# A change to a kernel

A Trainium2 kernel in Tile. Each change is traced through the code before it is run; then its result is given, and at the end why.

## The inputs

From the reference program:

~~~python
D_MODEL = 1024
BATCH = 1
SEQ = 512
DEPTH = 1
CTX_LEN = 256
GRID_W = 64
W_BRANCH = D_MODEL
N_BRANCH = 3
LRU_BLOCKS = 8
LRU_BW = W_BRANCH // LRU_BLOCKS
LRU_C = 8.0
CONV_W = 4
DIFF_HEAD_DIM = 64
DIFF_V_DIM = 2 * DIFF_HEAD_DIM
DIFF_HEADS = W_BRANCH // DIFF_V_DIM
SGU_GROUPS = 8
CHUNK = 128
Q_BLOCK = 128
ROPE_BASE = 10000.0
LN_EPS = 1e-5
RMS_EPS = 1e-5
D_IN = 9 * W_BRANCH + N_BRANCH * D_MODEL
SPLIT_POINTS = tuple(W_BRANCH * i for i in range(1, 10))
f32 = jnp.float32
kernel_name = "hybrid_rglru_diffattn_sgu_diffusion_block"
_first_inputs = setup_inputs
_narrow_inputs = setup_inputs
~~~

The reference program's inputs, by name, type and shape:

~~~text
x: float32 [1, 512, 1024]
c: float32 [1, 1024]
ctx: float32 [1, 256, 1024]
c_ctx: float32 [1024]
w_ada: float32 [1, 1024, 3072]
b_ada: float32 [1, 3072]
w_in: float32 [1, 1024, 12288]
b_in: float32 [1, 12288]
conv_w: float32 [1, 4, 1024]
conv_b: float32 [1, 1024]
lru_wa: float32 [1, 2, 8, 128, 128]
lru_ba: float32 [1, 2, 1024]
lru_wx: float32 [1, 2, 8, 128, 128]
lru_bx: float32 [1, 2, 1024]
lru_lambda: float32 [1, 2, 1024]
diff_lambda: float32 [1, 4, 64]
diff_norm_g: float32 [1, 128]
sgu_ln_g: float32 [1, 1024]
sgu_ln_b: float32 [1, 1024]
sgu_w: float32 [1, 8, 128, 128]
sgu_b: float32 [1, 8, 128]
w_branch: float32 [1, 3, 1024, 1024]
w_out: float32 [1, 1024, 1024]
ln_g: float32 [1, 1024]
ln_b: float32 [1, 1024]
~~~

## The kernel

This version passes the check below.

~~~python
from contextlib import ExitStack
import numpy as np
import concourse.bass as bass
import concourse.tile as tile
from concourse import mybir
from concourse.masks import make_identity
from concourse._compat import with_exitstack
F32 = mybir.dt.float32
F32R = mybir.dt.float32r
AF = mybir.ActivationFunctionType
ALU = mybir.AluOpType
PSUM = bass.MemoryType.PSUM
P = 128
D = 1024
KT = 8
T = 512
TC = 256
TA = T + TC
H = 8
CW = 256
ALPHA = 2.0 ** 0.25
EPS = 1e-5
@with_exitstack
def block_kernel(ctx, tc, x, c, cctx_in, c_ctx, w_ada, b_ada, w_in, b_in, conv_w, conv_b,
                 lru_wa, lru_ba, lru_wx, lru_bx, lru_lambda, diff_lambda, diff_norm_g,
                 sgu_ln_g, sgu_ln_b, sgu_w, sgu_b, w_branch, w_out, ln_g, ln_b,
                 rope_c, rope_s, out):
    nc = tc.nc
    V, S, G, PE = nc.vector, nc.scalar, nc.gpsimd, nc.tensor
    def f(ap):
        return ap.bitcast(F32)
    ctx.enter_context(tc.manual_schedule(engines={nc.tensor.engine}))
    cp = ctx.enter_context(tc.tile_pool(name="cp", bufs=1))
    gp = ctx.enter_context(tc.tile_pool(name="gp", bufs=1))
    wp = ctx.enter_context(tc.tile_pool(name="wp", bufs=2))
    acc = ctx.enter_context(tc.tile_pool(name="acc", bufs=2, space=PSUM))
    big = ctx.enter_context(tc.tile_pool(name="big", bufs=3, space=PSUM))
    def acc_t(name):
        return acc.tile([P, 512], F32, tag="acc", name=name)
    def big_t(name):
        return big.tile([P, 1024], F32, tag="big", name=name)
    def split(dst_h, dst_l, src):
        S.copy(dst_h, src)
        V.tensor_tensor(dst_l, src, f(dst_h), ALU.subtract)
    def mm3(ps, A, B, asl, bsl, first=True, last=True):
        n = len(asl)
        for i in range(n):
            ah, al = A[0][asl[i]], A[1][asl[i]]
            bh, bl = B[0][bsl[i]], B[1][bsl[i]]
            PE.matmul(ps, ah, bh, start=(first and i == 0), stop=False)
            PE.matmul(ps, ah, bl, start=False, stop=False)
            PE.matmul(ps, al, bh, start=False, stop=(last and i == n - 1))
    def proj_cm(ps, W, X, n0, n1, ks=range(KT)):
        mm3(ps, W, X, [np.s_[:, k, :] for k in ks], [np.s_[:, k, n0:n1] for k in ks],
            0 in ks, KT - 1 in ks)
    def proj_tm(ps, X, tt, W, ks=range(KT)):
        mm3(ps, X, W, [np.s_[:, k, tt * P:(tt + 1) * P] for k in ks],
            [np.s_[:, k, :] for k in ks], 0 in ks, KT - 1 in ks)
    reqs, pieces, raws, parts = [], [], {}, {}
    state = {"dma": 0, "conv": 0, "use": 0, "alloc": 0, "lo": G}
    def want(kind, src, c0):
        i = len(reqs)
        reqs.append((kind, src, c0, 1 if kind == "cm" else 2))
        pieces.extend([(i, 0)] if kind == "cm" else [(i, 0), (i, 1)])
    def w_dma():
        if state["dma"] >= len(pieces):
            return
        i, part = pieces[state["dma"]]
        kind, src, c0, _ = reqs[i]
        if kind == "cm":
            raw = wp.tile([P, KT, P], F32, tag="raw", bufs=3, name=f"raw{i}")
            nc.sync.dma_start(raw, src[:, c0:c0 + P].rearrange("(k p) c -> p k c", p=P))
        else:
            raw = wp.tile([P, KT // 2, CW], F32, tag="raw", bufs=3, name=f"raw{i}_{part}")
            nc.sync.dma_start(raw, src[part * 512:part * 512 + 512, c0:c0 + CW]
                              .rearrange("(k p) c -> p k c", p=P))
        raws[state["dma"]] = raw
        state["dma"] += 1
    def w_conv():
        j = state["conv"]
        i, part = pieces[j]
        kind = reqs[i][0]
        if kind == "cm":
            t = wp.tile([P, 2, KT, P], F32R, tag="w", bufs=4, name=f"w{i}")
            parts[i] = (t[:, 0], t[:, 1])
            h, l = parts[i]
        else:
            if part == 0:
                parts[i] = tuple(wp.tile([P, KT, CW], F32R, tag="w", bufs=4, name=f"w{i}{n}")
                                 for n in "hl")
            h, l = (t[:, 4 * part:4 * part + 4] for t in parts[i])
        if part == 0:
            state["alloc"] += reqs[i][3]
        S.copy(h, raws[j])
        state["lo"].tensor_tensor(l, raws[j], f(h), ALU.subtract)
        state["conv"] += 1
        w_dma()
    def pump(n=1):
        for _ in range(n):
            if state["conv"] >= len(pieces):
                return
            i, part = pieces[state["conv"]]
            held = sum(r[3] for r in reqs[:max(state["use"] - 1, 0)])
            if part == 0 and state["alloc"] + reqs[i][3] - held > 4:
                return
            w_conv()
    def w_next():
        i = state["use"]
        state["use"] += 1
        while state["conv"] < len(pieces) and pieces[state["conv"]][0] <= i:
            w_conv()
        return parts[i]
    win = w_in[0]
    def want_qk(h):
        want("cm", win, 3 * D + h * P)
        want("cm", win, 2 * D + h * P)
    def want_v(p):
        want("tm", win, 4 * D + p * CW)
    def want_gb(h):
        want("cm", win, 5 * D + h * P)
    plan = [("gb", 0, 0), ("gb", 1, 0), ("qk", 2, 3), ("v", 1, 5.5), ("qk", 3, 7), ("qk", 4, 11),
            ("v", 2, 13.5), ("qk", 5, 15), ("qk", 6, 19), ("v", 3, 21.5), ("qk", 7, 23), ("gb", 2, 0),
            ("gb", 3, 0), ("gb", 4, 0), ("gb", 5, 0), ("gb", 6, 31), ("gb", 7, 32)]
    want_qk(0)
    want_qk(1)
    want_v(0)
    for kind, i, _ in plan:
        {"qk": want_qk, "v": want_v, "gb": want_gb}[kind](i)
    want("cm", win, 0)
    for g in range(8):
        if g < 7:
            want("cm", win, (g + 1) * P)
        want("cm", win, 10 * D + g * P)
        want("cm", w_branch[0, 1], g * P)
    for g in range(8):
        want("cm", win, D + g * P)
    for j in range(4):
        want("tm", win, 7 * D + j * CW)
    for g in range(8):
        want("cm", win, 9 * D + g * P)
        want("cm", w_branch[0, 0], g * P)
    for j in range(4):
        want("tm", win, 6 * D + j * CW)
    for g in range(8):
        want("cm", win, 8 * D + g * P)
    for g in range(8):
        want("cm", win, 11 * D + g * P)
    for g in range(8):
        want("cm", w_branch[0, 2], g * P)
    for j in range(4):
        want("tm", w_out[0], j * CW)
    ident = cp.tile([P, P], F32, name="ident")
    make_identity(nc, ident)
    ones = cp.tile([P, P], F32, name="ones")
    V.memset(ones, 1.0 / P)
    epst = cp.tile([P, 1], F32, name="epst")
    V.memset(epst, EPS)
    tiny = cp.tile([P, 1], F32, name="tiny")
    V.memset(tiny, 2.0 ** -100)
    sc16 = cp.tile([P, 16], F32, name="sc16")
    colA = cp.tile([P, P], F32, name="colA")
    colB = cp.tile([P, P], F32, name="colB")
    colC = cp.tile([P, P], F32, name="colC")
    mods = cp.tile([P, 4, KT], F32, name="mods")
    gcol = cp.tile([P, 1], F32, name="gcol")
    nlam = cp.tile([P, 1], F32, name="nlam")
    lam1 = cp.tile([P, 1], F32, name="lam1")
    vbias = cp.tile([P, 8], F32, name="vbias")
    n8sp = cp.tile([P, 16], F32, name="n8sp")
    p8sp = cp.tile([P, 16], F32, name="p8sp")
    xh = gp.tile([P, 2, KT, T], F32R, tag="x", name="xhl")
    X = (xh[:, 0], xh[:, 1])
    chl = gp.tile([P, 2, KT, TC], F32R, tag="c", name="chl")
    C = (chl[:, 0], chl[:, 1])
    def bcol(t):
        return colC[:, t:t + 1]
    pre = {}
    with tc.tile_pool(name="hd", bufs=1) as hd:
        xtok = hd.tile([P, 4, D], F32, name="xtok")
        ctok = hd.tile([P, 2, D], F32, name="ctok")
        rowA = hd.tile([P, P], F32, name="rowA")
        V.memset(rowA, 0.0)
        nc.sync.dma_start(rowA[0:8, :], c[0].rearrange("(k p) -> k p", p=P))
        nc.sync.dma_start(rowA[8:16, :], c_ctx.rearrange("(k p) -> k p", p=P))
        nc.sync.dma_start(rowA[16:40, :], b_ada[0].rearrange("(k p) -> k p", p=P))
        w32 = hd.tile([P, KT, 32], F32, name="w32")
        V.memset(w32, 0.0)
        rowB = hd.tile([P, P], F32, name="rowB")
        rowC = hd.tile([P, P], F32, name="rowC")
        V.memset(rowB, 0.0)
        V.memset(rowC, 0.0)
        dl = hd.tile([P, 4, 64], F32, name="dl")
        adaw = {}
        def load_ada(r):
            for c0 in (256 * r, 1024 + 256 * r):
                adaw[c0] = hd.tile([P, KT, 256], F32, tag="ada", bufs=6, name=f"ada{c0}")
            n = KT // 2 if r == 0 else KT
            for k0 in range(0, KT, n):
                for c0 in (256 * r, 1024 + 256 * r):
                    nc.sync.dma_start(adaw[c0][:, k0:k0 + n],
                                      w_ada[0][k0 * P:(k0 + n) * P, c0:c0 + 256]
                                      .rearrange("(k p) c -> p k c", p=P))
        def load_x(r):
            cs = slice(256 * r, 256 * r + 256)
            nc.sync.dma_start(xtok[:, :, cs], x[0].rearrange("(t p) d -> p t d", p=P)[:, :, cs])
        def load_c(r):
            cs = slice(256 * r, 256 * r + 256)
            nc.sync.dma_start(ctok[:, :, cs],
                              cctx_in[0].rearrange("(t p) d -> p t d", p=P)[:, :, cs])
        load_x(0)
        load_ada(0)
        w_dma()
        w_dma()
        load_c(0)
        load_x(1)
        load_ada(1)
        w_dma()
        w_conv()
        w_conv()
        load_c(1)
        load_x(2)
        load_ada(2)
        load_c(2)
        load_x(3)
        load_c(3)
        tb = big_t("tcolA")
        PE.transpose(tb[:, 0:P], rowA, ident)
        V.tensor_copy(colA, tb[:, 0:P])
        sg = hd.tile([P, 16], F32, name="sg16")
        S.activation(sg, colA[:, 0:16], AF.Sigmoid)
        V.tensor_tensor(sc16, sg, colA[:, 0:16], ALU.mult)
        V.tensor_copy(w32[:, :, 0], sc16[:, 0:8])
        V.tensor_copy(w32[:, :, 1], sc16[:, 8:16])
        adas = {}
        def ada_mm(r):
            ps = acc_t(f"ada{r}")
            for k in range(KT):
                for j in range(4):
                    c0 = 256 * r + (1024 if j >= 2 else 0)
                    PE.matmul(ps[32 * j:32 * j + 32, 0:P], w32[:, k, :],
                              adaw[c0][:, k, (j % 2) * P:(j % 2) * P + P],
                              start=(k == 0), stop=(k == KT - 1), tile_position=(0, 32 * j))
            sb = hd.tile([P, P], F32, tag="adas", bufs=2, name=f"adas{r}")
            V.tensor_copy(sb, ps[:, 0:P])
            adas[r] = sb
        def ada_cols(r):
            tp = acc_t(f"adat{r}")
            PE.transpose(tp[:, 0:P], adas[r], ident)
            tv = tp[:, 0:P].rearrange("p (t j i) -> p t j i", t=2, j=2)
            for i in range(2):
                for sc in range(2):
                    o = 16 + 8 * sc + 2 * r
                    V.scalar_tensor_tensor(mods[:, 2 * i + sc, 2 * r:2 * r + 2], tv[:, sc, :, i],
                                           float(sc), colA[:, o:o + 2], op0=ALU.add, op1=ALU.add)
        def to_cm(r, i):
            tok, n = ((xtok, T), (ctok, TC))[i]
            tps = [big_t(f"x{i}_0")] if r == 0 else [acc_t(f"x{i}_{r}{j}") for j in range(2 - i)]
            pss = []
            for j in range(2):
                k = 2 * r + j
                ps = tps[j][:, 0:n] if len(tps) == 2 else tps[0][:, j * n:j * n + n]
                for tt in range(n // P):
                    PE.transpose(ps[:, tt * P:(tt + 1) * P], tok[:, tt, k * P:(k + 1) * P], ident)
                pss.append(ps)
            return pss
        def modulate(r, i, pss):
            dst, n = ((xh, T), (chl, TC))[i]
            for j in range(2):
                k = 2 * r + j
                xm = hd.tile([P, n], F32, tag=f"xm{i}", bufs=2, name=f"xm{i}_{k}")
                V.tensor_scalar(xm, pss[j], mods[:, 2 * i + 1, k:k + 1], mods[:, 2 * i, k:k + 1],
                                op0=ALU.mult, op1=ALU.add)
                S.copy(dst[:, 0, k, :], xm)
                (V if i == 0 else G).tensor_tensor(dst[:, 1, k, :], xm, f(dst[:, 0, k, :]),
                                                   ALU.subtract)
        x0 = to_cm(0, 0)
        ada_mm(0)
        ada_cols(0)
        load_ada(3)
        bi = b_in[0].rearrange("(k p) -> k p", p=P)
        nc.sync.dma_start(rowC[0:96, :], bi)
        nc.sync.dma_start(rowB[104:105, :], diff_norm_g)
        nc.sync.dma_start(dl, diff_lambda[0].rearrange("r d -> (r d)").partition_broadcast(P))
        nc.sync.dma_start(rowB[72:88, :], lru_lambda[0].rearrange("d (k p) -> (d k) p", p=P))
        nc.sync.dma_start(rowB[0:32, :], conv_w[0].rearrange("j (k p) -> (j k) p", p=P))
        nc.sync.dma_start(rowB[32:40, :], conv_b[0].rearrange("(k p) -> k p", p=P))
        nc.sync.dma_start(rowB[40:56, :], lru_ba[0].rearrange("d (k p) -> (d k) p", p=P))
        nc.sync.dma_start(rowB[56:72, :], lru_bx[0].rearrange("d (k p) -> (d k) p", p=P))
        nc.sync.dma_start(rowB[88:96, :], sgu_b[0])
        modulate(0, 0, x0)
        modulate(0, 1, to_cm(0, 1))
        state["use"] = 4
        bks = [big_t(f"pre{i}") for i in range(3)]
        for h in range(2):
            pre["k", h], pre["q", h] = bks[h][:, 0:512], bks[h][:, 512:1024]
            pre["kc", h] = bks[2][:, 512 * h:512 * h + TC]
        for r in range(4):
            ks = range(2 * r, 2 * r + 2)
            proj_cm(pre["k", 0], parts[0], X, 0, T, ks)
            proj_cm(pre["q", 0], parts[1], X, 0, T, ks)
            if r == 3:
                proj_cm(pre["kc", 0], parts[0], C, 0, TC, ks)
            else:
                ada_mm(r + 1)
            if r == 0:
                w_conv()
                w_conv()
            proj_cm(pre["k", 1], parts[2], X, 0, T, ks)
            if r < 3:
                ada_cols(r + 1)
                modulate(r + 1, 0, to_cm(r + 1, 0))
            proj_cm(pre["q", 1], parts[3], X, 0, T, ks)
            if r < 3:
                modulate(r + 1, 1, to_cm(r + 1, 1))
            if r < 3:
                proj_cm(pre["kc", 0], parts[0], C, 0, TC, ks)
            proj_cm(pre["kc", 1], parts[2], C, 0, TC, ks)
        w_conv()
        w_conv()
        tb = acc_t("tcolB")
        PE.transpose(tb[:, 0:P], rowC, ident)
        PE.transpose(tb[:, P:2 * P], rowB, ident)
        V.tensor_copy(colC, tb[:, 0:P])
        V.tensor_copy(colB, tb[:, P:2 * P])
        pr = hd.tile([P, 2, 64], F32, name="pr")
        V.tensor_tensor(pr, dl[:, 0:4:2, :], dl[:, 1:4:2, :], ALU.mult)
        l2 = hd.tile([P, 2], F32, name="l2")
        V.tensor_reduce(l2, pr, mybir.AxisListType.X, ALU.add)
        e2 = hd.tile([P, 2], F32, name="e2")
        S.preload_act_table_set("natural_log_exp_and_others")
        S.activation(e2, l2, AF.Exp)
        V.scalar_tensor_tensor(nlam, e2[:, 1:2], -(0.8 - 0.6), e2[:, 0:1], op0=ALU.add,
                               op1=ALU.subtract)
        V.tensor_scalar(lam1, nlam, 1.0, None, op0=ALU.add)
        V.tensor_scalar(vbias, colC[:, 32:40], lam1, None, op0=ALU.mult)
        V.tensor_scalar(gcol, colB[:, 104:105], 1.0 - (0.8 - 0.6), None, op0=ALU.mult)
    sp16 = {n: cp.tile([P, 16], F32, name="sp" + n) for n in ("ab", "mx", "y", "z", "z2", "q")}
    def softplus():
        lam = colB[:, 72:88]
        ab, mx, y, z, z2, q = (sp16[n] for n in ("ab", "mx", "y", "z", "z2", "q"))
        ops = [lambda: V.tensor_scalar(ab, lam, -1.0, None, op0=ALU.mult),
               lambda: V.tensor_scalar(mx, ab, 0.0, None, op0=ALU.max),
               lambda: V.tensor_tensor(ab, ab, lam, ALU.max),
               lambda: S.activation(y, ab, AF.Exp, scale=-1.0),
               lambda: V.tensor_scalar(z, y, 2.0, None, op0=ALU.add),
               lambda: V.reciprocal(z, z),
               lambda: V.tensor_tensor(z, z, y, ALU.mult),
               lambda: V.tensor_tensor(z2, z, z, ALU.mult),
               lambda: V.memset(q, 2.0 / 19)]
        for n in range(17, 0, -2):
            ops.append(lambda: V.tensor_tensor(q, q, z2, ALU.mult))
            ops.append(lambda n=n: V.tensor_scalar(q, q, 2.0 / n, None, op0=ALU.add))
        ops += [lambda: V.tensor_tensor(q, q, z, ALU.mult),
                lambda: V.tensor_tensor(q, q, mx, ALU.add),
                lambda: V.tensor_scalar(p8sp, q, 8.0, None, op0=ALU.mult),
                lambda: V.tensor_scalar(n8sp, q, -8.0, None, op0=ALU.mult)]
        for fn in ops:
            chore(0.08, "softplus", fn)
    ob = gp.tile([P, H, T], F32, tag="h", name="ob")
    shmask = [(i + 16) % 32 for i in range(32)]
    at = tc.alloc_tile_pool(name="at", bufs=1, reuse_waits="tile")
    ropc = at.tile([P, T], F32, name="ropc")
    rops = at.tile([P, T], F32, name="rops")
    nc.sync.dma_start(ropc, rope_c)
    nc.sync.dma_start(rops, rope_s)
    vhl, qds, kds, sbs = {}, {}, {}, {}
    chores = []
    def chore(cost, tag, fn):
        chores.append((cost, tag, fn))
    turn = [None]
    def drain(budget):
        while chores and budget > 0:
            tags = []
            for _, t, _ in chores:
                if t not in tags:
                    tags.append(t)
            tag = tags[1] if len(tags) > 1 and turn[0] == tags[0] else tags[0]
            j = next(j for j, ch in enumerate(chores) if ch[1] == tag)
            cost, turn[0], fn = chores.pop(j)
            budget -= cost
            fn()
    def drain_tag(tag):
        while any(t == tag for _, t, _ in chores):
            drain(0.01)
    zq = []
    def z_evac(ps, b, name):
        if name in ("k1", "q1"):
            z = ob[:, 6 + (name == "q1"), :]
            S.activation(z, ps, AF.Identity, bias=b)
            return z
        if len(zq) >= 2:
            drain_tag(zq.pop(0))
        z = at.tile([P, T], F32, tag="z", bufs=2, name="z" + name)
        S.activation(z, ps, AF.Identity, bias=b)
        zq.append(name)
        return z
    def rope(z, name):
        t = {}
        def c0():
            t[0] = at.tile([P, T], F32, tag="t1", bufs=2, name="t1" + name)
            V.stream_shuffle(t[0], z, shmask)
            G.tensor_tensor(z, z, ropc, ALU.mult)
        chore(0.6, name, c0)
        chore(0.6, name, lambda: V.tensor_tensor(t[0], t[0], rops, ALU.mult))
        chore(0.6, name, lambda: V.tensor_tensor(z, z, t[0], ALU.add))
    def q_evac(h, ps):
        n = f"q{h}"
        z = z_evac(ps, bcol(16 + h), n)
        rope(z, n)
        qd = at.tile([P, 4, T], F32R, tag="qd", bufs=2, name="qd" + n)
        qds[h] = qd
        def hi():
            for m in range(2):
                a = slice(64 * m, 64 * m + 64)
                if h < 2:
                    S.mul(qd[a, 2 * m, :], z[a], 0.125)
                else:
                    V.tensor_scalar(qd[a, 2 * m, :], z[a], 0.125, None, op0=ALU.mult)
        def fin(m):
            a, b = slice(64 * m, 64 * m + 64), slice(64 - 64 * m, 128 - 64 * m)
            V.scalar_tensor_tensor(qd[a, 2 * m + 1, :], z[a], 0.125, f(qd[a, 2 * m, :]),
                                   op0=ALU.mult, op1=ALU.subtract)
            G.dma_start(qd[b, 2 * m:2 * m + 2, :], qd[a, 2 * m:2 * m + 2, :])
        chore(0.7, n, hi)
        chore(0.6, n, lambda: fin(0))
        chore(0.6, n, lambda: fin(1))
    def k_split(n, kd, z, sl):
        def hi():
            for m in range(2):
                a = slice(64 * m, 64 * m + 64)
                if n[1:] in "01":
                    S.copy(kd[a, m, sl], z[a])
                else:
                    V.tensor_copy(kd[a, m, sl], z[a])
        def lo(m):
            a, b = slice(64 * m, 64 * m + 64), slice(64 - 64 * m, 128 - 64 * m)
            V.tensor_tensor(kd[b, m, sl], z[a], f(kd[a, m, sl]), ALU.subtract)
        w = (sl.stop - sl.start) / 960
        chore(w + 0.15, n, hi)
        chore(w + 0.07, n, lambda: lo(0))
        chore(w + 0.07, n, lambda: lo(1))
    def k_evac(h, ps):
        n = f"k{h}"
        z = z_evac(ps, bcol(24 + h), n)
        rope(z, n)
        kds[h] = at.tile([P, 2, TA], F32R, tag="kd", bufs=2, name="kd" + n)
        k_split(n, kds[h], z, slice(0, T))
    def kc_evac(h, ps):
        drain_tag(f"c{h - 1}")
        zc = at.tile([P, TC], F32, tag="zc", bufs=1, name=f"zc{h}")
        S.activation(zc, ps, AF.Identity, bias=bcol(24 + h))
        k_split(f"c{h}", kds[h], zc, slice(T, TA))
    def v_alloc(p):
        for h in (2 * p, 2 * p + 1):
            vhl[h] = (at.tile([P, 6, P], F32R, tag="vh", bufs=3, name=f"vh{h}"),
                      at.tile([P, 6, P], F32R, tag="vl", bufs=3, name=f"vl{h}"))
    def v_evac(p, tt, ps):
        for hh in range(2):
            vh, vl = vhl[2 * p + hh]
            split(vh[:, tt, :], vl[:, tt, :], ps[:, hh * P:(hh + 1) * P])
    def v_group(p, W, tt):
        if p == 0 and 2 <= tt < 5:
            ps = big_t(f"v{p}_{tt}")
        else:
            ps = acc_t(f"v{p}_{tt}")
        if tt < 4:
            proj_tm(ps[:, 0:CW], X, tt, W)
        else:
            proj_tm(ps[:, 0:CW], C, tt - 4, W)
        pump()
        v_evac(p, tt, ps[:, 0:CW])
    def ob_gate(h):
        G.tensor_tensor(ob[:, h, :], ob[:, h, :], sbs[h], ALU.mult)
    done = set()
    def units(kind, i):
        W = {}
        if kind == "qk":
            def u0():
                W[0] = w_next()
                ps = acc_t(f"k{i}")
                proj_cm(ps, W[0], X, 0, T)
                pump()
                k_evac(i, ps)
            def u1():
                ps = acc_t(f"kc{i}")
                proj_cm(ps[:, 0:TC], W[0], C, 0, TC)
                pump()
                kc_evac(i, ps[:, 0:TC])
            def u2():
                ps = acc_t(f"q{i}")
                proj_cm(ps, w_next(), X, 0, T)
                pump()
                q_evac(i, ps)
            return [(5.2, u0), (2.6, u1), (5.2, u2)]
        if kind == "v":
            def mk(tt):
                def u():
                    if tt == 0:
                        vhl["w", i] = w_next()
                        v_alloc(i)
                    v_group(i, vhl["w", i], tt)
                return u
            return [(2.6, mk(tt)) for tt in range(6)]
        def u():
            ps = acc_t(f"gb{i}")
            proj_cm(ps, w_next(), X, 0, T)
            pump()
            sg = at.tile([P, T], F32, tag="sg", bufs=3, name=f"sgb{i}")
            S.activation(sg, ps, AF.Sigmoid, bias=bcol(40 + i))
            V.scalar_tensor_tensor(sg, ps, bcol(40 + i), sg, op0=ALU.add, op1=ALU.mult)
            sbs[i] = sg
            if i in done:
                ob_gate(i)
            S.preload_act_table_set("natural_log_exp_and_others")
        return [(5.2, u)]
    for h in range(2):
        k_evac(h, pre["k", h])
        q_evac(h, pre["q", h])
        kc_evac(h, pre["kc", h])
        if h == 0:
            drain(3)
    state["lo"] = G
    for _, u in units("v", 0):
        u()
        drain(2.0)
    es, sms, wts = {}, {}, {}
    def scores(i):
        h, qt = divmod(i, 4)
        for t in (f"q{h}", f"k{h}", f"c{h}"):
            drain_tag(t)
        qs = slice(qt * P, (qt + 1) * P)
        sps = []
        for m in range(2):
            sp = big_t(f"s{i}_{m}")
            for sl in (slice(0, 512), slice(512, TA)):
                for j in range(2):
                    PE.matmul(sp[:, sl], qds[h][:, 2 * m + j, qs], kds[h][:, m, sl],
                              start=(j == 0), stop=(j == 1))
            sps.append(sp)
        return sps
    def softmax(i, sps):
        sm = at.tile([P, 2], F32, tag="sm", bufs=2, name=f"sm{i}")
        mxn = at.tile([P, 2], F32, tag="mxn", bufs=2, name=f"mxn{i}")
        es[i] = []
        for m in range(2):
            V.tensor_reduce(mxn[:, m:m + 1], sps[m][:, 0:TA], mybir.AxisListType.X, ALU.max,
                            negate=True)
            e = sps[1][:, 0:TA]
            if m == 0:
                e = at.tile([P, TA], F32, tag="e0", bufs=2, name=f"e0_{i}")
            S.activation(e, sps[m][:, 0:TA], AF.Exp, bias=mxn[:, m:m + 1], accum_out=sm[:, m:m + 1])
            es[i].append(e)
        V.reciprocal(sm[:, 0:1], sm[:, 0:1])
        S.mul(es[i][0], es[i][0], sm[:, 0:1])
        sms[i] = sm
    def combine(i):
        sm, (e0, e1) = sms[i], es[i]
        V.reciprocal(sm[:, 1:2], sm[:, 1:2])
        V.tensor_tensor(sm[:, 1:2], sm[:, 1:2], nlam, ALU.mult)
        V.scalar_tensor_tensor(e0, e1, sm[:, 1:2], e0, op0=ALU.mult, op1=ALU.add)
    def transp(i):
        tp = big_t(f"t{i}")
        for kt in range(6):
            PE.transpose(tp[:, kt * P:(kt + 1) * P], es[i][0][:, kt * P:(kt + 1) * P], ident)
        return tp
    def wt_split(i, tp):
        h, qt = divmod(i, 4)
        if qt == 0:
            wts[h] = (at.tile([P, 6, T], F32R, tag="wth", name=f"wth{h}"),
                      at.tile([P, 6, T], F32R, tag="wtl", name=f"wtl{h}"))
        qs = slice(qt * P, (qt + 1) * P)
        split(wts[h][0][:, :, qs], wts[h][1][:, :, qs],
              tp[:, 0:TA].rearrange("p (k q) -> p k q", k=6))
    def values(h):
        ps = acc_t(f"o{h}")
        ix = [np.s_[:, kt, :] for kt in range(6)]
        mm3(ps, vhl[h], wts[h], ix, ix)
        sq = at.tile([P, T], F32, tag="sg", bufs=3, name=f"sq{h}")
        S.activation(sq, ps, AF.Square, bias=vbias[:, h:h + 1])
        V.tensor_scalar(ob[:, h, :], ps, vbias[:, h:h + 1], gcol, op0=ALU.add, op1=ALU.mult)
        return sq
    def rms(h, sq):
        pm = acc_t(f"ms{h}")
        PE.matmul(pm, ones, sq, start=True, stop=True)
        S.activation(sq, pm, AF.Ln, bias=epst)
        S.activation(sq, sq, AF.Exp, scale=-0.5)
        G.tensor_tensor(ob[:, h, :], ob[:, h, :], sq, ALU.mult)
        done.add(h)
        if h in sbs:
            ob_gate(h)
    def after_scores(i, sqs):
        h, qt = divmod(i, 4)
        if qt == 0 and h > 0:
            sqs.append((h - 1, values(h - 1)))
        wt_split(i, transp(i))
    def finish(sqs):
        while sqs:
            rms(*sqs.pop(0))
    sqs = []
    todo = [(t, e, u) for kind, j, e in plan for t, u in units(kind, j)]
    pace, spent = 6.0, 0.0
    todo.pop(0)[2]()
    for i in range(4 * H):
        softmax(i, scores(i))
        drain(1.6)
        combine(i)
        spent = max(spent, pace * (i - 0.5))
        n = 0
        while n == 0 or (todo and spent < pace * (i + 1) - 2.5 and i + 0.5 >= todo[0][1]):
            if todo and i + 0.5 * (n > 0) >= todo[0][1]:
                t, _, u = todo.pop(0)
                spent += t
                u()
            if n == 0:
                if i > 0:
                    after_scores(i - 1, sqs)
                drain(2.5)
            else:
                finish(sqs)
                drain(1.0)
            n += 1
        finish(sqs)
        if i == 20:
            softplus()
        pump()
    drain(99)
    while len(todo) > 1:
        todo.pop(0)[2]()
    after_scores(31, sqs)
    todo.pop(0)[2]()
    sqs.append((7, values(7)))
    ps0 = acc_t("xa0")
    W = w_next()
    proj_cm(ps0, W, X, 0, T)
    pump()
    finish(sqs)
    ps1 = acc_t("xac0")
    proj_cm(ps1[:, 0:TC], W, C, 0, TC)
    at.release()
    g2 = ctx.enter_context(tc.tile_pool(name="g2", bufs=1, reuse_waits="tile"))
    hs = g2.tile([P, 2, KT, T], F32R, tag="hs", name="hsB")
    ha = g2.tile([P, H, T], F32, tag="h2", name="ha")
    HS = (hs[:, 0], hs[:, 1])
    lr = tc.alloc_tile_pool(name="lr", bufs=1, reuse_waits="tile")
    NJ = T + 2 + TC
    lraw, lws, xcs, xhl2, RIA = {}, {}, {}, {}, {}
    def lru_dma(g):
        wl = lr.tile([P, 4, P], F32, tag="lw", bufs=1, name=f"lw{g}")
        for j, w in enumerate((lru_wa, lru_wx)):
            nc.sync.dma_start(wl[:, j:4:2, :], w[0, :, g].rearrange("d p q -> p d q"))
        lraw[g] = wl
    def lru_w(g):
        lwh = lr.tile([P, 4, P], F32R, tag="lwh", bufs=1, name=f"lwh{g}")
        lwl = lr.tile([P, 4, P], F32R, tag="lwl", bufs=1, name=f"lwl{g}")
        S.copy(lwh, lraw[g])
        G.tensor_tensor(lwl, lraw[g], f(lwh), ALU.subtract)
        lws[g] = (lwh, lwl)
        if g < 7:
            lru_dma(g + 1)
    pad = lr.tile([P, 773], F32, name="pad")
    for a, b in ((0, 2), (514, 516), (772, 773)):
        V.memset(pad[:, a:b], 0.0)
    def conv_in(g, ps0, ps1):
        V.tensor_scalar(pad[:, 2:514], ps0, bcol(g), None, op0=ALU.add)
        V.tensor_scalar(pad[:, 516:772], ps1[:, 0:TC], bcol(g), None, op0=ALU.add)
    def conv(g):
        xc = lr.tile([P, NJ], F32, tag="xc", bufs=2, name=f"xc{g}")
        V.tensor_scalar(xc, pad[:, 0:NJ], colB[:, g:g + 1], colB[:, 32 + g:33 + g],
                        op0=ALU.mult, op1=ALU.add)
        for jj in range(1, 4):
            V.scalar_tensor_tensor(xc, pad[:, jj:jj + NJ], colB[:, 8 * jj + g:8 * jj + g + 1], xc,
                                   op0=ALU.mult, op1=ALU.add)
        xcs[g] = xc
    def conv_split(g):
        xch = lr.tile([P, NJ], F32R, tag="xch", bufs=1, name=f"xch{g}")
        xcl = lr.tile([P, NJ], F32R, tag="xcl", bufs=1, name=f"xcl{g}")
        S.copy(xch, xcs[g])
        G.tensor_tensor(xcl, xcs[g], f(xch), ALU.subtract)
        xhl2[g] = (xch, xcl)
    def blockdiag(g):
        RI = []
        for d in range(2):
            for w, bc in ((0, 40), (1, 56)):
                ps = big_t(f"ri{g}{d}{w}")
                for sl in (slice(0, 512), slice(512, NJ)):
                    mm3(ps[:, sl], lws[g], xhl2[g], [np.s_[:, 2 * d + w, :]], [np.s_[:, sl]])
                t = lr.tile([P, NJ], F32, tag=f"ri{w}", bufs=2, name=f"rt{g}{d}{w}")
                S.activation(t, ps[:, 0:NJ], AF.Sigmoid,
                             bias=colB[:, bc + 8 * d + g:bc + 8 * d + g + 1])
                RI.append(t)
        R, I = [RI[0], RI[2]], [RI[1], RI[3]]
        A = []
        for d in range(2):
            G.tensor_tensor(I[d], I[d], xcs[g], ALU.mult)
        for d in range(2):
            a = lr.tile([P, NJ], F32, tag="a", bufs=2, name=f"a{g}{d}")
            S.activation(a, R[d], AF.Exp, scale=n8sp[:, 8 * d + g:8 * d + g + 1])
            A.append(a)
            S.activation(R[d], R[d], AF.Tanh, scale=p8sp[:, 8 * d + g:8 * d + g + 1])
        for d in range(2):
            a2 = lr.tile([P, NJ], F32, tag="a2", bufs=1, name=f"a2{g}{d}")
            S.activation(a2, A[d], AF.Square)
            V.scalar_tensor_tensor(R[d], a2, 1.0, R[d], op0=ALU.add, op1=ALU.mult)
        RIA[g] = (R, I, A)
    def lru_sqrt(g):
        for r in RIA[g][0]:
            S.activation(r, r, AF.Sqrt, bias=tiny)
    def lru_scan(g):
        R, I, A = RIA[g]
        for d in range(2):
            a, bt, h = A[d], I[d], R[d]
            V.tensor_tensor(bt, bt, h, ALU.mult)
            if d == 0:
                V.tensor_tensor_scan(h[:, 514:770], a[:, 514:770], bt[:, 514:770], 0.0,
                                     ALU.mult, ALU.add)
                V.tensor_tensor_scan(ha[:, g, :], a[:, 0:512], bt[:, 0:512],
                                     h[:, 769:770], ALU.mult, ALU.add)
            else:
                V.tensor_tensor_scan(h[:, 514:770][:, ::-1], a[:, 514:770][:, ::-1],
                                     bt[:, 514:770][:, ::-1], 0.0, ALU.mult, ALU.add)
                V.tensor_tensor_scan(h[:, 0:512][:, ::-1], a[:, 0:512][:, ::-1],
                                     bt[:, 0:512][:, ::-1], h[:, 514:515], ALU.mult, ALU.add)
                V.tensor_tensor(ha[:, g, :], ha[:, g, :], h[:, 0:512], ALU.add)
    lru_dma(0)
    conv_in(0, ps0, ps1)
    conv(0)
    lru_w(0)
    conv_split(0)
    macc = None
    for g in range(8):
        if g < 7:
            W = w_next()
            ps0 = acc_t(f"xa{g + 1}")
            proj_cm(ps0, W, X, 0, T)
            pump()
            ps1 = acc_t(f"xac{g + 1}")
            proj_cm(ps1[:, 0:TC], W, C, 0, TC)
            pump()
            conv_in(g + 1, ps0, ps1)
        if g > 0:
            lru_scan(g - 1)
        if g < 7:
            conv(g + 1)
        if g == 0:
            for h in range(8):
                split(hs[:, 0, h, :], hs[:, 1, h, :], ob[:, h, :])
            macc = gp.tile([P, KT, T], F32, tag="h", name="macc")
        ps = acc_t(f"gt1{g}")
        proj_cm(ps, w_next(), X, 0, T)
        pump()
        sgm = lr.tile([P, T], F32, tag="sgm", bufs=1, name=f"sgm1{g}")
        S.activation(sgm, ps, AF.Sigmoid, bias=bcol(80 + g))
        blockdiag(g)
        if g < 7:
            lru_w(g + 1)
            conv_split(g + 1)
        ps = acc_t(f"y1{g}")
        proj_cm(ps, w_next(), HS, 0, T)
        pump()
        V.tensor_tensor(macc[:, g, :], ps, sgm, ALU.mult)
        lru_sqrt(g)
    ps0 = acc_t("ga0")
    proj_cm(ps0, w_next(), X, 0, T)
    pump()
    lru_scan(7)
    lr.release()
    state["lo"] = V
    sp = tc.alloc_tile_pool(name="sp", bufs=1, reuse_waits="tile")
    def silu_gate(col0, hsrc, hset, name, ps=None, before=None):
        for g in range(8):
            if ps is None:
                ps = acc_t(f"{name}{g}")
                proj_cm(ps, w_next(), X, 0, T)
                pump()
            if before is not None:
                before(g)
            sg = sp.tile([P, T], F32, tag="sg", bufs=2, name=f"sg{name}{g}")
            b = bcol(col0 * 8 + g)
            S.activation(sg, ps, AF.Sigmoid, bias=b)
            V.scalar_tensor_tensor(sg, ps, b, sg, op0=ALU.add, op1=ALU.mult)
            V.tensor_tensor(sg, sg, hsrc(g), ALU.mult)
            split(hset[:, 0, g, :], hset[:, 1, g, :], sg)
            ps = None
    hsA = g2.tile([P, 2, KT, T], F32R, tag="hs", name="hsA")
    silu_gate(1, lambda g: ha[:, g, :], hsA, "ga", ps=ps0)
    def bcast(src, name):
        t = sp.tile([P, D], F32, tag="bc", bufs=2, name=name)
        nc.sync.dma_start(t, src.partition_broadcast(P))
        return t
    def proj_tokens(dst, bias, name):
        for j in range(4):
            W = w_next()
            for tt in range(4):
                ps = acc_t(f"{name}{j}_{tt}")
                proj_tm(ps[:, 0:CW], X, tt, W)
                pump()
                V.tensor_tensor(dst[:, tt, j * CW:(j + 1) * CW], ps[:, 0:CW],
                                bias[:, j * CW:(j + 1) * CW], ALU.add)
    vz = sp.tile([P, 4, D], F32, name="vz")
    proj_tokens(vz, bcast(b_in[0, 7 * D:8 * D], "bvv"), "sv")
    lg = bcast(sgu_ln_g[0], "lg")
    lb = bcast(sgu_ln_b[0], "lb")
    mv = sp.tile([P, 4, 2], F32, name="mv")
    rs = sp.tile([P, 4], F32, name="rs")
    def ln_stats():
        for tt in range(4):
            st = sp.tile([P, 2, 6], F32, tag="st", bufs=2, name=f"st{tt}")
            for i in range(2):
                V.bn_stats(st[:, i, :], vz[:, tt, i * 512:(i + 1) * 512])
            V.bn_aggr(mv[:, tt, :], st)
        S.activation(rs, mv[:, :, 1], AF.Sqrt, bias=epst)
        V.reciprocal(rs, rs)
    def ln_apply(tt):
        V.tensor_scalar(vz[:, tt, :], vz[:, tt, :], mv[:, tt, 0:1], rs[:, tt:tt + 1],
                        op0=ALU.subtract, op1=ALU.mult)
        V.tensor_tensor(vz[:, tt, :], vz[:, tt, :], lg, ALU.mult)
        V.tensor_tensor(vz[:, tt, :], vz[:, tt, :], lb, ALU.add)
    wss = []
    wsall = sp.tile([P, 8, P], F32, name="wsall")
    nc.sync.dma_start(wsall, sgu_w[0].rearrange("g p q -> p g q"))
    def sgu_w_prep(g):
        ws = wsall[:, g, :]
        tp = big_t(f"wst{g}")
        PE.transpose(tp[:, 0:P], ws, ident)
        wsh = sp.tile([P, P], F32R, tag=f"wsh{g}", name=f"wsh{g}")
        wsl = sp.tile([P, P], F32R, tag=f"wsl{g}", name=f"wsl{g}")
        split(wsh, wsl, tp[:, 0:P])
        wss.append((wsh, wsl))
    ln_stats()
    for g in range(8):
        ps = acc_t(f"gt0{g}")
        proj_cm(ps, w_next(), X, 0, T)
        pump()
        sgm = sp.tile([P, T], F32, tag="sg", bufs=2, name=f"sgm0{g}")
        S.activation(sgm, ps, AF.Sigmoid, bias=bcol(72 + g))
        ps = acc_t(f"y0{g}")
        proj_cm(ps, w_next(), (hsA[:, 0], hsA[:, 1]), 0, T)
        pump()
        V.tensor_tensor(sgm, ps, sgm, ALU.mult)
        V.tensor_tensor(macc[:, g, :], macc[:, g, :], sgm, ALU.add)
        if g % 2 == 0:
            ln_apply(g // 2)
        sgu_w_prep(g)
    u = gp.tile([P, 4, D], F32, tag="c", name="u")
    proj_tokens(u, bcast(b_in[0, 6 * D:7 * D], "bu"), "u")
    def sgu_mm(g):
        vnh = sp.tile([P, 4, P], F32R, tag="vnh", bufs=1, name=f"vnh{g}")
        vnl = sp.tile([P, 4, P], F32R, tag="vnl", bufs=1, name=f"vnl{g}")
        gs = slice(g * P, (g + 1) * P)
        split(vnh, vnl, vz[:, :, gs])
        ps = big_t(f"sgu{g}")[:, 0:T].rearrange("p (n c) -> p n c", n=4)
        mm3(ps, wss[g], (vnh, vnl), [np.s_[:, :]], [np.s_[:, :, :]])
        V.scalar_tensor_tensor(u[:, :, gs], ps, colB[:, 88 + g:89 + g], u[:, :, gs], op0=ALU.add,
                               op1=ALU.mult)
    sut = {}
    def su_before(g):
        if g < 7:
            sgu_mm(g + 1)
        tp = big_t(f"su{g}")
        for tt in range(4):
            PE.transpose(tp[:, tt * P:(tt + 1) * P], u[:, tt, g * P:(g + 1) * P], ident)
        sut[g] = tp[:, 0:T]
    sgu_mm(0)
    hsC = g2.tile([P, 2, KT, T], F32R, tag="hs", name="hsC")
    silu_gate(8, lambda g: sut[g], hsC, "gc", before=su_before)
    sgc = g2.tile([P, KT, T], F32, tag="h2", name="sgc")
    for g in range(8):
        ps = acc_t(f"gt2{g}")
        proj_cm(ps, w_next(), X, 0, T)
        pump()
        S.activation(sgc[:, g, :], ps, AF.Sigmoid, bias=bcol(88 + g))
    sp.release()
    op = ctx.enter_context(tc.tile_pool(name="op", bufs=1, reuse_waits="tile"))
    lg = op.tile([P, D], F32, name="lgo")
    nc.sync.dma_start(lg, ln_g[0].partition_broadcast(P))
    lb = op.tile([P, D], F32, name="lbo")
    nc.sync.dma_start(lb, ln_b[0].partition_broadcast(P))
    gt = op.tile([P, D], F32, name="gt")
    nc.sync.dma_start(gt, b_ada[0, 2 * D:3 * D].partition_broadcast(P))
    adg = {}
    w32 = op.tile([P, KT, 32], F32, name="w32o")
    V.memset(w32, 0.0)
    V.tensor_copy(w32[:, :, 0], sc16[:, 0:8])
    def gate_load(r):
        for j in range(4):
            c0 = 2 * D + j * 256 + r * P
            t = op.tile([P, KT, P], F32, tag=f"adg{j}", name=f"adg{r}{j}")
            nc.sync.dma_start(t, w_ada[0][:, c0:c0 + P].rearrange("(k p) c -> p k c", p=P))
            adg[j] = t
    def gate_row(r):
        ps = big_t(f"gr{r}")
        for k in range(KT):
            for j in range(4):
                PE.matmul(ps[32 * j:32 * j + 32, 0:P], w32[:, k, :], adg[j][:, k, :],
                          start=(k == 0), stop=(k == KT - 1), tile_position=(0, 32 * j))
        sb = op.tile([P, P], F32, tag="grs", bufs=2, name=f"grs{r}")
        V.tensor_copy(sb, ps[:, 0:P])
        gb = op.tile([P, 4, P], F32, tag="grb", bufs=1, name=f"grb{r}")
        for j in range(4):
            G.partition_broadcast(gb[:, j, :], sb[32 * j:32 * j + 1, :])
        gv = gt.rearrange("p (j r c) -> p j r c", j=4, r=2)[:, :, r, :]
        V.tensor_tensor(gv, gv, gb, ALU.add)
    gate_load(0)
    xr = gp.tile([P, 4, D], F32, tag="c", name="xr")
    mhl = gp.tile([P, 2, KT, T], F32R, tag="x", name="mhl")
    for g in range(8):
        ps = acc_t(f"y2{g}")
        proj_cm(ps, w_next(), (hsC[:, 0], hsC[:, 1]), 0, T)
        pump()
        V.tensor_tensor(sgc[:, g, :], ps, sgc[:, g, :], ALU.mult)
        V.tensor_tensor(macc[:, g, :], macc[:, g, :], sgc[:, g, :], ALU.add)
        split(mhl[:, 0, g, :], mhl[:, 1, g, :], macc[:, g, :])
        if g == 1:
            nc.sync.dma_start(xr, x[0].rearrange("(t p) d -> p t d", p=P))
        if g == 2:
            gate_row(0)
            gate_load(1)
        if g == 5:
            gate_row(1)
    M = (mhl[:, 0], mhl[:, 1])
    sto = op.tile([P, 4, 3, 6], F32, name="sto")
    def outp(tt, j, W):
        ps = acc_t(f"out{tt}_{j}")
        proj_tm(ps[:, 0:CW], M, tt, W)
        pump()
        cs = slice(j * CW, (j + 1) * CW)
        tm = op.tile([P, CW], F32, tag="tm", bufs=2, name=f"tm{tt}_{j}")
        V.tensor_tensor(tm, ps[:, 0:CW], gt[:, cs], ALU.mult)
        V.scalar_tensor_tensor(xr[:, tt, cs], xr[:, tt, cs], ALPHA, tm, op0=ALU.mult, op1=ALU.add)
    for j in range(2):
        W = w_next()
        for tt in range(4):
            outp(tt, j, W)
            if j == 1:
                V.bn_stats(sto[:, tt, 0, :], xr[:, tt, 0:512])
    W2 = w_next()
    W3 = w_next()
    cut = 768
    for tt in range(4):
        outp(tt, 2, W2)
        outp(tt, 3, W3)
        V.bn_stats(sto[:, tt, 1, :], xr[:, tt, 512:1024])
        mv = op.tile([P, 2], F32, tag="mvo", bufs=2, name=f"mvo{tt}")
        V.bn_aggr(mv, sto[:, tt, 0:2, :])
        rs = op.tile([P, 1], F32, tag="rso", bufs=2, name=f"rso{tt}")
        S.activation(rs, mv[:, 1:2], AF.Sqrt, bias=epst)
        V.reciprocal(rs, rs)
        nm = op.tile([P, 1], F32, tag="nmo", bufs=2, name=f"nmo{tt}")
        V.scalar_tensor_tensor(nm, mv[:, 0:1], -1.0, rs, op0=ALU.mult, op1=ALU.mult)
        a, b = xr[:, tt, 0:cut], xr[:, tt, cut:D]
        S.activation(b, b, AF.Identity, bias=nm, scale=rs)
        G.tensor_tensor(b, b, lg[:, cut:D], ALU.mult)
        G.tensor_tensor(b, b, lb[:, cut:D], ALU.add)
        V.scalar_tensor_tensor(a, a, mv[:, 0:1], lg[:, 0:cut], op0=ALU.subtract, op1=ALU.mult)
        V.scalar_tensor_tensor(a, a, rs, lb[:, 0:cut], op0=ALU.mult, op1=ALU.add)
        nc.sync.dma_start(out[0, tt * P:(tt + 1) * P, :], xr[:, tt, :])
_INS = ["x", "c", "ctx", "c_ctx", "w_ada", "b_ada", "w_in", "b_in", "conv_w", "conv_b",
        "lru_wa", "lru_ba", "lru_wx", "lru_bx", "lru_lambda", "diff_lambda", "diff_norm_g",
        "sgu_ln_g", "sgu_ln_b", "sgu_w", "sgu_b", "w_branch", "w_out", "ln_g", "ln_b"]
_OUTS = [((1, T, D), "float32")]
def _rope_tables():
    grid_w, nf = 64, 16
    t = np.arange(T)
    freqs = np.float32(10000.0) ** (-np.arange(nf, dtype=np.float32) / np.float32(nf))
    row = (t // grid_w).astype(np.float32)
    col = (t % grid_w).astype(np.float32)
    cs = np.empty((P, T), np.float32)
    sn = np.empty((P, T), np.float32)
    for p in range(P):
        a, half, k = (p // 32) % 2, (p // 16) % 2, p % 16
        ang = (row if a == 0 else col) * freqs[k]
        cs[p] = np.cos(ang)
        sn[p] = np.sin(ang) if half else -np.sin(ang)
    return cs, sn
def kernel(**inputs):
    import concourse.bacc as _bacc
    import concourse.tile as _tile
    from concourse import mybir as _mybir
    from concourse.bass_utils import run_bass_kernel_spmd as _run
    nc = _bacc.Bacc("TRN2", target_bir_lowering=False, num_devices=1)
    arrays, args = {}, []
    given = {name: np.ascontiguousarray(inputs[name]) for name in _INS}
    given["rope_c"], given["rope_s"] = _rope_tables()
    for name, a in given.items():
        arrays[f"in_{name}_dram"] = a
        args.append(nc.dram_tensor(f"in_{name}_dram", a.shape, _mybir.dt.from_np(a.dtype),
                                   kind="ExternalInput").ap())
    for i, (shape, dtype) in enumerate(_OUTS):
        dt = _mybir.dt.from_np(np.dtype(dtype))
        args.append(nc.dram_tensor(f"out_{i}_dram", shape, dt, kind="ExternalOutput").ap())
    with _tile.TileContext(nc) as tc:
        block_kernel(tc, *args)
    r = _run(nc, [arrays], core_ids=[0])
    return r.results[0]["out_0_dram"]
~~~

## The check

Each version is built for the chip and then run in the instruction-level simulator with its race detector on. The run must end, and the outputs must be finite and agree with the reference within bounds. A version can fail by a data race, a semaphore race, a deadlock, NaN or inf, wrong values, a read of memory that it has not written, or a refusal by the build. The simulator fills memory that was never written with NaN and refuses most reads of bytes that still belong to an earlier tile. Tile gives a tile its slot at its first write; tiles of one tag take their slots in the order in which the code first writes them, while other ready work may be reordered; a deadlock over slots is found when the kernel is built. The race detector takes semaphore waits and drains, with what follows from them, as order. Queue order serves between TensorE's matmuls and transposes, except in the row-tile case below; on another engine it does not order a compute instruction's write after an earlier compute instruction's read, whatever the distance. It also counts as data races, when nothing orders them, two engines on one PSUM bank and 32-partition quadrant, reads included; two matmuls from different row tiles of one tiling mode into one bank and quadrant; and two Pool instructions in which different Q7 cores both read or both write the same 16 partitions, the cores being counted from each operand's start partition. A wait on an engine's compute instruction covers its earlier compute instructions. Most reads of SBUF or PSUM bytes last written under another tensor's name are refused, padding included.

## Change 1, to the kernel above

~~~diff
--- before.py
+++ after.py
@@ -118,9 +118,9 @@
         want("tm", win, 4 * D + p * CW)
     def want_gb(h):
         want("cm", win, 5 * D + h * P)
-    plan = [("gb", 0, 0), ("gb", 1, 0), ("qk", 2, 3), ("v", 1, 5.5), ("qk", 3, 7), ("qk", 4, 11),
-            ("v", 2, 13.5), ("qk", 5, 15), ("qk", 6, 19), ("v", 3, 21.5), ("qk", 7, 23), ("gb", 2, 0),
-            ("gb", 3, 0), ("gb", 4, 0), ("gb", 5, 0), ("gb", 6, 31), ("gb", 7, 32)]
+    plan = [("gb", 0, 0), ("gb", 1, 0), ("gb", 2, 0), ("gb", 3, 0), ("qk", 2, 3), ("v", 1, 5.5),
+            ("qk", 3, 7), ("qk", 4, 11), ("v", 2, 13.5), ("qk", 5, 15), ("qk", 6, 19),
+            ("v", 3, 21.5), ("qk", 7, 23), ("gb", 4, 0), ("gb", 5, 0), ("gb", 6, 31), ("gb", 7, 32)]
     want_qk(0)
     want_qk(1)
     want_v(0)
@@ -472,6 +472,7 @@
     def ob_gate(h):
         G.tensor_tensor(ob[:, h, :], ob[:, h, :], sbs[h], ALU.mult)
     done = set()
+    sgb = gp.tile([P, KT, T], F32, tag="h", name="sgb")
     def units(kind, i):
         W = {}
         if kind == "qk":
@@ -505,7 +506,7 @@
             ps = acc_t(f"gb{i}")
             proj_cm(ps, w_next(), X, 0, T)
             pump()
-            sg = at.tile([P, T], F32, tag="sg", bufs=3, name=f"sgb{i}")
+            sg = sgb[:, i, :]
             S.activation(sg, ps, AF.Sigmoid, bias=bcol(40 + i))
             V.scalar_tensor_tensor(sg, ps, bcol(40 + i), sg, op0=ALU.add, op1=ALU.mult)
             sbs[i] = sg
@@ -575,7 +576,7 @@
         ps = acc_t(f"o{h}")
         ix = [np.s_[:, kt, :] for kt in range(6)]
         mm3(ps, vhl[h], wts[h], ix, ix)
-        sq = at.tile([P, T], F32, tag="sg", bufs=3, name=f"sq{h}")
+        sq = at.tile([P, T], F32, tag="sq", bufs=2, name=f"sq{h}")
         S.activation(sq, ps, AF.Square, bias=vbias[:, h:h + 1])
         V.tensor_scalar(ob[:, h, :], ps, vbias[:, h:h + 1], gcol, op0=ALU.add, op1=ALU.mult)
         return sq
~~~

### Trace

1. Hunks in order.
   - `plan` moves `("gb", 2, 0)` and `("gb", 3, 0)` to directly after `gb 1`. This changes the order of `reqs`, `pieces` and `todo`.
   - A new tile `sgb = gp.tile([P, KT, T], F32, tag="h", name="sgb")` joins pool `gp` (`bufs=1`), tag `h`.
   - In the gb unit, `sg` becomes the slice `sgb[:, i, :]` and no longer comes from `at` tag `sg` with 3 buffers.
   - `sq` in `values` moves from `at` tag `sg` (3 buffers) to tag `sq` (2 buffers).

2. Plan order. Do weights still match their users? Both `want_*` and `todo` are built by walking `plan`, so `w_next()` hands out requests in the same order. After `todo.pop(0)` takes gb0, trips i=0, 1, 2 take gb1, gb2, gb3 at least. With `spent < pace * (i + 1) - 2.5`, i=0 gives spent = 0 + 5.2, against 3.5, so one unit. At i=1, `spent` is max(5.2, 3) + 5.2 = 10.4 against 9.5, so one unit. At i=2, 15.6 against 15.5, one unit.

3. Does qk2 arrive before `scores(8)` reads `qds[2]`? Its threshold is 3, and the n == 0 test is `i >= 3`. From i=3 at least one unit runs per trip, so u0, u1, u2 are done by i=5. v1 (6 units of 2.6, needed by `values(2)` at i=13) follows from i=6, and qk3 (13.0, needed at i=12) follows that. The running total from gb1 to qk3 is 15.6 + 13 + 15.6 + 13 = 57.2, and the pace permits up to 69.5 at i=11. The order of host calls holds, with no missing dictionary entry.

4. Space. `sgb` is 8 x 512 x 4 = 16 KiB per partition, the size `ob` and `macc` already give tag `h`, and that tag has one slot. In `at`, 3 x 2 KiB under `sg` become 2 x 2 KiB under `sq`. The total goes down, so this closes.

5. `sq` with two buffers. Is a third needed at once? `sqs` receives one entry per head from `after_scores`, and `finish(sqs)` runs `rms` in the same trip at the latest. The reader `G.tensor_tensor(ob[:, h, :], ob[:, h, :], sq, ALU.mult)` comes four trips before the next `values`. Two slots suffice.

6. New operand. `S.activation(sg, ps, AF.Sigmoid, ...)` and the `scalar_tensor_tensor` write an SBUF slice of [128, 512] F32, and `ob_gate` on Pool reads SBUF only. All legal; each slice i is written by its own gb unit before `ob_gate(i)` reads it.

7. Tag `h` itself. Who holds its single slot when `sgb` is first written? `ob = gp.tile([P, H, T], F32, tag="h", name="ob")` is first written in `z_evac`: for `"k1"` and `"q1"`, `z = ob[:, 6 + (name == "q1"), :]` followed by `S.activation(z, ps, ...)`. That happens in the `for h in range(2)` prologue, before the main loop. The first write to `sgb` is in gb0, called by `todo.pop(0)[2]()` after the prologue. So `ob` owns the slot and `sgb` must wait for its release.

8. When can `ob` be released? Only after all its accessors. Those include `V.tensor_scalar(ob[:, h, :], ps, ...)` in `values`, the product in `rms`, `ob_gate`, and finally the eight `split(hs[:, 0, h, :], hs[:, 1, h, :], ob[:, h, :])` in the g == 0 trip of the LRU loop, all after gb0.

9. Does any of them depend on `sgb`? `ob_gate(0)` is `G.tensor_tensor(ob[:, h, :], ob[:, h, :], sbs[h], ALU.mult)` with `sbs[0] = sgb[:, 0, :]`. It reads what gb0 writes. So gb0's Sigmoid waits for `ob` to be freed, `ob` is freed only after `ob_gate(0)`, and `ob_gate(0)` waits for the Sigmoid. That is a closed cycle independent of schedule.

10. A second cycle shows the same thing. The gb0 PSUM tile in tag `acc` (2 buffers) cannot be drained while its Sigmoid waits. TensorE is under `manual_schedule`, so its order is kept; the later acc tiles, gb1 and gb2, cannot both be served, and `values(0)` never gets its bank.

11. Could `macc` rescue the slot? It shares tag `h` but is first written after `sgb` and only queues behind it. Nothing offers a second slot, since `gp` is opened with `bufs=1` and the call passes no `bufs`.

12. Weighing: plan order, space, operands and `sq` all close. The slot cycle of steps 7 to 9 is certain on every schedule and arises before anything runs; the build should report it as a deadlock over slots.

Verdict before the run: it deadlocks (chance of passing: 2 in 100).

### Result

The version deadlocked.

~~~text
DeadlockException: Deadlock detected!
Tile sgb_657 (needed by I-938, InstActivation from kernel.py::510) is waiting for a slot of tag 'h' of pool 'gp' (bufs=1); all of that tag's slots are held by ob_649.
Tile w11h_1173 (needed by I-1175, InstTensorCopy from kernel.py::94) is waiting for a slot of tag 'w' of pool 'wp' (bufs=4); all of that tag's slots are held by w10_1048, w7_933, w8_988, w9_996.
Tile gb2_1023 (needed by I-1024, InstMatmult from kernel.py::50) is waiting for a slot of tag 'acc' of pool 'acc' (bufs=2); all of that tag's slots are held by gb0_908, gb1_963.
Tile raw13_1177 (needed by I-1178, InstDMACopy from kernel.py::72) is waiting for a slot of tag 'raw' of pool 'wp' (bufs=3); all of that tag's slots are held by raw11_0_991, raw11_1_999, raw12_1051.
If the tiles on a line above must be live at the same time, raise bufs= for their tag or give some of them another tag.
  line 992, in kernel: with _tile.TileContext(nc) as tc:
~~~

## Trying a fix

Steps 7 to 9 found it: `sgb_657`, first written by the Sigmoid I-938, waits for the one `h` slot held by `ob_649`, whose accessors include `ob_gate(0)`. The `gb2_1023`, `w11h_1173` and `raw13_1177` lines follow. Early gates need storage that does not wait for `ob`.

~~~diff
--- before.py
+++ after.py
@@ -473,5 +473,4 @@
         G.tensor_tensor(ob[:, h, :], ob[:, h, :], sbs[h], ALU.mult)
     done = set()
-    sgb = gp.tile([P, KT, T], F32, tag="h", name="sgb")
     def units(kind, i):
         W = {}
@@ -507,5 +506,8 @@
             proj_cm(ps, w_next(), X, 0, T)
             pump()
-            sg = sgb[:, i, :]
+            if i < 4:
+                sg = ob[:, i + 2, :]
+            else:
+                sg = at.tile([P, T], F32, tag="sg", bufs=1, name=f"sgb{i}")
             S.activation(sg, ps, AF.Sigmoid, bias=bcol(40 + i))
             V.scalar_tensor_tensor(sg, ps, bcol(40 + i), sg, op0=ALU.add, op1=ALU.mult)
~~~

Gates 0 to 3 lie in `ob` slices 2 to 5, clear of `z` in 6 and 7. Each is consumed at trips 5, 9, 13, 17, before `values` overwrites it at 13, 17, 21, 25. Gates 4 to 7 follow one another through one `sg` slot. That 2 KiB plus 4 KiB of `sq` equals the original 6 KiB. The remaining risk is tracking of the interleaved slices. Chance of passing: 90 in 100.

The patched version passed the check.

The run confirms that the patched version builds and meets the check; it was not run on a chip. The patch cures the fault: gb0's Sigmoid writes a slice of `ob`, which needs no second `h` slot. The early gates and the `sq` tag stay. The separate gate tile is given up, and gates 4 to 7 take turns in one slot. Gate tiles under a tag of their own, where space allows, are another place.

## Why change 1 failed

The deciding rule, which the message bears out, is that a tile of a full tag waits until the holder's last accessor is done. Tag `h` has only one slot because pool `gp` is opened with `bufs=1`. Before the change each gate was a tile of `at` under tag `sg`, so no writer of a gate waited for `ob` to be released. `macc` shares the slot safely, since its first write comes after the last `split` of `ob` and no access to `ob` reads it.

On a chip. The build stops while the instructions are being ordered, so no program exists and nothing reaches a chip.

The trace in hindsight. Steps 7 to 9 decided it, and the message bears out step 10 as well.

Step 3 has two false phrases. "follows from i=6": at i=5 the inner test `i + 0.5 >= todo[0][1]` is 5.5 >= 5.5 and `spent` is 28.6 against 33.5, so v1 starts at i=5, with two units there. "From i=3 at least one unit runs per trip" fails at i=10: qk3 ends at i=9, and qk4's threshold is 11 against 10.5. Neither touches the finding. Step 5's "one entry per head from `after_scores`" fails for head 7, whose entry is appended directly after the loop. Its "four trips before the next `values`" fails for the last head: `values(6)` and its `rms` run at i=29, and `values(7)` comes right after trip 31; two slots still suffice, and the patched version passed with them.

To carry over. When a new tile joins a tag, find which tiles hold its slots at the new tile's first write. If all the slots are held, and every holder has a remaining access that waits, directly or through other instructions, for the new tile's first write, the build stops in a deadlock. With `bufs=1` there is only one holder to check.
